# A change to a kernel

A Trainium2 kernel in raw Bass. Each change is traced through the code before it is run; then its result is given, and at the end why.

## The inputs

From the reference program:

~~~python
D_MODEL = 2048
BATCH = 1
SEQ = 512
DEPTH = 1
DEC_BATCH = 8
DEC_SEQ = 4
PAST_LEN = 2048
PAGE_SIZE = 128
D_MIX = D_MODEL
N_GROUPS = 4
D_GROUP = D_MIX // N_GROUPS
HEAD_DIM = 64
N_HEADS_FOX = D_GROUP // HEAD_DIM
N_HEADS_SB = D_GROUP // HEAD_DIM
POOL_WINDOWS = (2, 4, 8, 16)
POOL_MAX = max(POOL_WINDOWS)
POOL_CH = D_GROUP // len(POOL_WINDOWS)
CONV_W = 4
LRU_BLOCKS = 8
LRU_BLOCK_DIM = D_GROUP // LRU_BLOCKS
LRU_C = 8.0
D_FF = 4 * D_MODEL
D_IN = 9 * D_GROUP + N_HEADS_FOX
QBLOCK = 128
FORGET_BIAS = 2.0
EPS = 1e-6
kernel_name = 'hybrid_pool_rglru_fox_stickbreak_step'
~~~

The reference program's inputs, by name, type and shape:

~~~text
x_prompt: float32 [1, 512, 2048]
x_sample: float32 [8, 4, 2048]
cache_fox_kv: float32 [1, 160, 128, 2, 8, 64]
cache_fox_logf: float32 [1, 160, 128, 8]
cache_sb_kv: float32 [1, 160, 128, 2, 8, 64]
state_pool: float32 [1, 8, 15, 512]
state_conv: float32 [1, 8, 3, 512]
state_lru: float32 [1, 8, 512]
page_table: int32 [8, 16]
norm1_g: float32 [1, 2048]
w_in: float32 [1, 2048, 4616]
pool_w: float32 [1, 4, 128, 128]
pool_scale: float32 [1, 512]
conv_w: float32 [1, 4, 512]
conv_b: float32 [1, 512]
lru_wa: float32 [1, 8, 64, 64]
lru_ba: float32 [1, 512]
lru_wx: float32 [1, 8, 64, 64]
lru_bx: float32 [1, 512]
lru_lambda: float32 [1, 512]
fox_bf: float32 [1, 8]
fox_q_g: float32 [1, 64]
fox_k_g: float32 [1, 64]
out_g: float32 [1, 2048]
w_out: float32 [1, 2048, 2048]
norm2_g: float32 [1, 2048]
w_up: float32 [1, 2048, 8192]
w_down: float32 [1, 8192, 2048]
~~~

## The kernel

This version passes the check below. Parts that the changes do not touch are left out, as marked.

~~~python
from contextlib import ExitStack
import numpy as np
import concourse.bass as bass
from concourse import mybir
F32 = mybir.dt.float32
F32R = mybir.dt.float32r
I32 = mybir.dt.int32
ALU = mybir.AluOpType
ACT = mybir.ActivationFunctionType
AX_X = mybir.AxisListType.X
P = 128
D_MODEL, D_GROUP, D_FF = 2048, 512, 8192
SEQ, DEC_BATCH, DEC_SEQ = 512, 8, 4
NEW = DEC_BATCH * DEC_SEQ
TOK = SEQ + NEW
HALF = TOK // 2
PAGE, PAST = 128, 2048
PAGES = PAST // PAGE
POOL_PAGES = 160
HEADS, HEAD_DIM = 8, 64
PAIRS = HEADS // 2
KEYS = PAST + NEW
KT = D_MODEL // P
GT = D_GROUP // P
ROWS = 32
POOL_MAX, CONV_W = 16, 4
LRU_C = 8.0
EPS = 1e-6
MASKED = -1.0e30
CHUNK = 2048
IN_GROUPS, OUT_GROUPS, FF_CHUNKS = 9, 4, 16
C_IN = 1
C_OUT = C_IN + 4 * IN_GROUPS
C_MLP = C_OUT + 4 * OUT_GROUPS
CHUNKS = C_MLP + 8 * FF_CHUNKS
U_POOL, X_LRU, G_LRU, FQ, FK, FV, SQ, SK, SV = range(9)
Y_POOL, Y_LRU, Y_SB, Y_FOX = U_POOL, X_LRU, G_LRU, FQ
_W = [("norm1", 16), ("norm2", 16), ("out_g", 16), ("pool_scale", 4), ("conv_w", 16), ("conv_b", 4),
# ... lines 39 to 43 left out
N_PARAM = _at
_K = [("ident", P), ("ones", P), ("same_head", P), ("fox_mask", P), ("sb_mask", P),
# ... lines 46 to 50 left out
N_CONST = _at
def build_step(nc, xT, weights, params, consts, neg_head, neg_seq, pool_w, lru_w, state_pool,
# ... lines 53 to 55 left out
    BASE = 16512
    A_CONST = BASE
    A_RAW = A_CONST + 8192
    A_PROJ = A_RAW + 6 * CHUNK * 4
    SLOT = GT * TOK * 4
    A_ACT = A_PROJ + IN_GROUPS * SLOT
    A_END = 229344
    A_KEEP = A_END - 29824
    def at(name, shape, dt, offset):
        return nc.alloc_sbuf_tensor_at(name, shape, dt, offset=offset)
    class Region:
        def __init__(self, start, end):
            self.next, self.end = start, end
        def take(self, name, shape, dt=F32):
            size = int(np.prod(shape[1:])) * 4
            t = at(name, shape, dt, self.next)
            self.next += (size + 31) // 32 * 32
            assert self.next <= self.end, (name, self.next, self.end)
            return t
# ... lines 75 to 82 left out
    w_raw = [r.take(f"w_raw{i}", [P, CHUNK]) for i in range(2)]
    w_hi = [r.take(f"w_hi{i}", [P, CHUNK], F32R) for i in range(2)]
    w_lo = [r.take(f"w_lo{i}", [P, CHUNK], F32R) for i in range(2)]
    proj = at("proj", [P, IN_GROUPS, GT, TOK], F32, A_PROJ)
    act_hi = at("act_hi", [P, KT, TOK], F32R, A_ACT)
    act_lo = at("act_lo", [P, KT, TOK], F32R, A_ACT + KT * TOK * 4)
    x_in = at("x_in", [P, KT, TOK], F32, A_PROJ + 5 * SLOT)
    r = Region(A_PROJ, A_PROJ + SLOT)
    n1_tmp = [r.take(f"n1_tmp{i}", [P, TOK]) for i in range(4)]
    r = Region(A_KEEP, A_END)
    q_pad = [r.take(f"q_pad{x}", [P, DEC_BATCH, PAIRS, ROWS]) for x in range(2)]
    v_new = [r.take(f"v_new{x}", [NEW, D_GROUP]) for x in range(2)]
    k_new = [r.take(f"k_new{x}", [P, PAIRS, NEW]) for x in range(2)]
    log_decay = r.take("log_decay", [DEC_BATCH * HEADS, KEYS])
    neg_seq_sb = r.take("neg_seq_sb", [DEC_BATCH * HEADS, DEC_BATCH * P])
    neg_head_sb = r.take("neg_head_sb", [HEADS, HEADS * P])
    r = Region(A_ACT, A_KEEP)
    lx = r.take("lx", [P, GT, TOK])
    lr = r.take("lr", [P, GT, TOK])
# ... lines 102 to 110 left out
    seq_h = r.take("seq_h", [P, GT, DEC_BATCH, DEC_SEQ + 1])
    r = Region(A_KEEP, A_END)
    pool_w_sb = r.take("pool_w_sb", [P, GT, P])
    lru_w_sb = r.take("lru_w_sb", [P, 2, GT, P])
# ... lines 115 to 119 left out
    pool_d = [r.take(f"pool_d{i}", [P, TOK]) for i in range(2)]
    r = Region(A_ACT, A_KEEP)
    v_tok = [r.take(f"v_tok{x}", [P, GT, D_GROUP]) for x in range(2)]
    pf = [r.take(f"pf{i}", [P, SEQ]) for i in range(3)]
    ps = [r.take(f"ps{i}", [P, SEQ]) for i in range(2)]
    pa = [r.take(f"pa{i}", [P, SEQ]) for i in range(2)]
    pc = [r.take(f"pc{i}", [P, SEQ]) for i in range(2)]
    ptf = [r.take(f"ptf{i}", [P, SEQ]) for i in range(2)]
    pts = [r.take(f"pts{i}", [P, SEQ]) for i in range(2)]
    stat = r.take("stat", [P, 3, 4])
    c_prompt = r.take("c_prompt", [HEADS, SEQ])
    r = Region(A_PROJ + G_LRU * SLOT, A_PROJ + (G_LRU + 1) * SLOT)
    sq_tmp = [r.take(f"sq_tmp{i}", [P, TOK]) for i in range(2)]
    rs_tmp = [r.take(f"rs_tmp{i}", [P, TOK]) for i in range(2)]
    r = Region(A_PROJ + 4 * SLOT, A_KEEP)
    k_ring = r.take("k_ring", [P, 2, 4, PAIRS, PAGE])
    v_ring = r.take("v_ring", [P, PAGES, D_GROUP])
    s_fox = r.take("s_fox", [P, KEYS])
    s_z = r.take("s_z", [P, KEYS])
    s_l = r.take("s_l", [P, KEYS])
    s_r = r.take("s_r", [P, KEYS])
    p_t = r.take("p_t", [P, 2, 4, P])
    o_sb = r.take("o_sb", [P, P])
    q_now = [r.take(f"q_now{x}", [P, PAIRS, ROWS]) for x in range(2)]
    neg_now = r.take("neg_now", [DEC_BATCH * HEADS, P])
    dstat = r.take("dstat", [P, 4])
    hid_hi = at("hid_hi", [P, 2, GT, TOK], F32R, A_PROJ)
    hid_lo = at("hid_lo", [P, 2, GT, TOK], F32R, A_PROJ + 2 * SLOT)
    x_res = at("x_res", [P, KT, TOK], F32, A_PROJ + 4 * SLOT)
    r = Region(A_PROJ + 8 * SLOT, A_ACT)
    n2_tmp = [r.take(f"n2_tmp{i}", [P, TOK]) for i in range(4)]
    bank = ctx.enter_context(nc.psum_tensor("bank", [P, 8, 512], F32))
    def pair_of(n):
        q = n % 4
        return bank[:, 2 * q:2 * q + 2, 0:HALF]
    def cc(name, a=0, n=1):
        return const[:, CONST[name] + a:CONST[name] + a + n]
    ident, ones, same_head = cc("ident", 0, P), cc("ones", 0, P), cc("same_head", 0, P)
    def pcol(name, k=0):
        return par[:, PARAM[name] + k:PARAM[name] + k + 1]
    D_NBA, D_NBX, D_SPL, D_FQ = 0, 4, 8, 12
    D_LE = 16
    def sem(name):
        return ctx.enter_context(nc.semaphore(name))
# ... lines 164 to 215 left out
    outs = sem("outs")
    f_score, s_score = sem("f_score"), sem("s_score")
    f_max = sem("f_max")
    f_exp = sem("f_exp")
    f_prob, s_prob = sem("f_prob"), sem("s_prob")
    s_ln = sem("s_ln")
    s_diff = sem("s_diff")
    f_pt, s_pt = sem("f_pt"), sem("s_pt")
    f_ptsb, s_ptsb = sem("f_ptsb"), sem("s_ptsb")
    f_av, s_av = sem("f_av"), sem("s_av")
    f_y, s_y = sem("f_y"), sem("s_y")
    q_staged, s_staged = sem("q_staged"), sem("s_staged")
    k_loaded = [sem(f"k_loaded{i}") for i in range(2)]
    v_loaded = [sem(f"v_loaded{i}") for i in range(4)]
    ld_ready = sem("ld_ready")
    d_rinv = sem("d_rinv")
    d_sp = sem("d_sp")
    d_sum = sem("d_sum")
    d_score = sem("d_score")
    d_copied = sem("d_copied")
    d_max = sem("d_max")
    d_exp = sem("d_exp")
    d_ln = sem("d_ln")
    d_diff = sem("d_diff")
    d_wgt = sem("d_wgt")
    d_pt = sem("d_pt")
    d_ptsb = sem("d_ptsb")
    d_av = sem("d_av")
    d_o = sem("d_o")
    d_ot = sem("d_ot")
    d_y = sem("d_y")
    xr_in = sem("xr_in")
    sq_in = sem("sq_in")
    hid_h = sem("hid_h")
    hid_l = sem("hid_l")
    n_outs = [0]
    class Own:
        def __init__(self, eng, s):
            self.eng, self.s, self.n = eng, s, 0
        def then(self, ins):
            ins.then_inc(self.s, 1)
            self.n += 1
            return self.n
        def wait(self, n=None):
            self.eng.wait_ge(self.s, self.n if n is None else n)
    ENGINES = 5
    def end_stage(eng, n):
        eng.sem_inc(stage_end, 1)
        eng.wait_ge(stage_end, ENGINES * n)
    def load_chunk(sp, c0, i=0, step=0):
        if not (c0 < 2 and step == 0):
            sp.wait_ge(w_low, c0 - 1 + step * i)
        sp.dma_start(w_raw[c0 % 2][:], weights[bass.ds(c0 + step * i, 1)].rearrange("a p n -> (a p) n")
                     ).then_inc(w_loaded[c0 % 2], 16)
    def high_part(act, c0, i=0, step=0):
        act.wait_ge(w_loaded[c0 % 2], 16 * (c0 // 2 + 1) + 8 * step * i)
        if not (c0 < 2 and step == 0):
            act.wait_ge(strips, 4 * (c0 - 1) + 4 * step * i)
        nc.scalar.activation(w_hi[c0 % 2][:], w_raw[c0 % 2][:], ACT.Copy).then_inc(w_high, 1)
    def low_part(dve, c0, i=0, step=0):
        dve.wait_ge(w_high, c0 + 1 + step * i)
        nc.vector.tensor_tensor(w_lo[c0 % 2][:], w_raw[c0 % 2][:], w_hi[c0 % 2][:].bitcast(F32),
                                ALU.subtract).then_inc(w_low, 1)
    def multiply(pe, c0, rhs_hi, rhs_lo, first, last, i=0, step=0, tile0=None, split=None):
        if split:
            pe.wait_ge(a_low, split)
        pe.wait_ge(w_low, c0 + 1 + step * i)
        hi = w_hi[c0 % 2][:].rearrange("p (k n) -> p k n", k=4)
        lo = w_lo[c0 % 2][:].rearrange("p (k n) -> p k n", k=4)
        for m in range(4):
            n, per = tile0
# ... lines 287 to 291 left out
            for k in range(4):
                cols = slice(m * P, m * P + P)
                begin, end = first and k == 0, last and k == 3
                for h in range(2):
                    t = slice(h * HALF, h * HALF + HALF)
# ... lines 297 to 304 left out
    def square_tiles(act, src, t0, tiles, tmp, k0, ready):
        for t in tiles:
            k = k0 + t
            ready(act, t)
            if t >= t0 + 2:
                act.wait_ge(summed, k - 1)
            elif t0 > 0:
                act.wait_ge(a_low, k - 1)
            nc.scalar.activation(tmp[t % 2][:], src(t), ACT.Square).then_inc(squares, 1)
    def norm_act(act, own, src, jobs, tmp, k0, j0, ready, between=None, squared=False):
        for j, (t0, n) in enumerate(jobs):
            if not squared:
                square_tiles(act, src, t0, range(t0, t0 + n), tmp, k0, ready)
            if between:
                between()
            act.wait_ge(sums_out, j0 + j + 1)
            if t0 > 0:
                act.wait_ge(normed, k0 + t0)
            rs = tmp[3][:].rearrange("p (h t) -> p h t", h=2)
            nc.scalar.activation(rs, bank[:, 0:2, 0:HALF], ACT.Ln, scale=1.0 / (n * P), bias=EPS
                                 ).then_inc(own.s, 1)
            own.n += 1
            own.wait()
            nc.scalar.activation(rs, rs, ACT.Exp, scale=-0.5).then_inc(rstd, 1)
            for t in range(t0, t0 + n):
                act.wait_ge(normed, k0 + t + 1)
                nc.scalar.activation(act_hi[:, t], tmp[t % 2][:], ACT.Copy).then_inc(a_high, 1)
    def sum_tiles(dve, t0, tiles, tmp, k0):
        for t in tiles:
            dve.wait_ge(squares, k0 + t + 1)
            if t == t0:
                nc.vector.tensor_copy(tmp[2][:], tmp[t % 2][:]).then_inc(summed, 1)
            else:
                dve.wait_ge(summed, k0 + t)
                nc.vector.tensor_tensor(tmp[2][:], tmp[2][:], tmp[t % 2][:], ALU.add).then_inc(summed, 1)
    def norm_dve(dve, src, gain, jobs, tmp, k0, j0, between=None, summed_up=False):
        for j, (t0, n) in enumerate(jobs):
            if not summed_up:
                if j > 0:
                    dve.wait_ge(sums_out, j0 + j)
                sum_tiles(dve, t0, range(t0, t0 + n), tmp, k0)
            if between:
                between()
            dve.wait_ge(rstd, j0 + j + 1)
            dve.wait_ge(summed, k0 + t0 + n)
            def low(t):
                dve.wait_ge(a_high, k0 + t + 1)
                nc.vector.tensor_tensor(act_lo[:, t], tmp[t % 2][:], act_hi[:, t].bitcast(F32),
                                        ALU.subtract).then_inc(a_low, 1)
            for t in range(t0, t0 + n):
                if t >= t0 + 2:
                    dve.wait_ge(a_low, k0 + t - 1)
                nc.vector.scalar_tensor_tensor(out=tmp[t % 2][:], in0=src(t), scalar=gain(t), in1=tmp[3][:],
                                               op0=ALU.mult, op1=ALU.mult).then_inc(normed, 1)
                if t > t0:
                    low(t - 1)
            low(t0 + n - 1)
            dve.wait_ge(a_low, k0 + t0 + n)
    def norm_pe(pe, jobs, tmp, k0, j0):
        for j, (t0, n) in enumerate(jobs):
            pe.wait_ge(summed, k0 + t0 + n)
            if j0 + j > 0:
                pe.wait_ge(rstd, j0 + j)
            for h in range(2):
                ins = nc.tensor.matmul(bank[:, h, 0:HALF], ones, tmp[2][:, h * HALF:h * HALF + HALF],
                                       start=True, stop=True)
            ins.then_inc(sums_out, 1)
    NORM1 = [(0, KT)]
    NORMY = [(GT * g, GT) for g in range(4)]
    NORM2 = [(0, KT)]
    y_slot = [Y_POOL, Y_LRU, Y_FOX, Y_SB]
    def y_src(t):
        return proj[:, y_slot[t // GT], t % GT]
    T_OUT = 1 + 4 * IN_GROUPS
    T_MLP = T_OUT + 4 * OUT_GROUPS
    T_LAST = T_MLP + 20 * FF_CHUNKS - 16
    UNITS = 4 * HEADS
    block = ctx.enter_context(nc.Block())
    @block.sync
    def _(sp):
# ... lines 385 to 389 left out
        load_chunk(sp, 1)
        with sp.Fori(0, (C_OUT - 1) // 2) as i:
            load_chunk(sp, 2, i, 2)
            load_chunk(sp, 3, i, 2)
        load_chunk(sp, C_OUT + 1)
        end_stage(sp, 1)
        sp.dma_start(pool_w_sb[:], pool_w).then_inc(small_in, 16)
# ... lines 397 to 423 left out
        for b in range(DEC_BATCH):
            sp.dma_start(log_decay[HEADS * b:HEADS * b + HEADS, PAST + DEC_SEQ * b:PAST + DEC_SEQ * b + DEC_SEQ],
                         logit[:, SEQ + DEC_SEQ * b:SEQ + DEC_SEQ * b + DEC_SEQ]).then_inc(table_in, 16)
        sp.wait_ge(outs, 16 * n_outs[0])
        sp.wait_ge(table_in, 16 * 8)
        end_stage(sp, 3)
        sp.dma_start(ids[:], page_ids).then_inc(table_in, 16)
        sp.wait_ge(table_in, 16 * 9)
        def load_keys(b, x, cache, first):
            for blk in range(4):
                for j in range(4):
                    page = sp.value_load(ids[0:1, bass.ds(PAGES * b + 4 * blk + j, 1)], min_val=0, max_val=POOL_PAGES - 1)
                    if j == 0 and not (first and blk < 2):
                        sp.wait_ge(d_score, 10 * b + 5 * x + (blk - 1 if blk >= 2 else blk - 2))
                    sp.dma_start(k_ring[:, blk % 2, j].rearrange("p h k -> p (h k)"),
                                 cache[bass.ds(page, 1)].rearrange("a p n -> (a p) n")).then_inc(k_loaded[blk % 2], 16)
        load_keys(0, 0, fox_k, True)
        load_keys(0, 1, sb_k, False)
        with sp.Fori(1, DEC_BATCH) as b:
            load_keys(b, 0, fox_k, False)
            load_keys(b, 1, sb_k, False)
        end_stage(sp, 4)
        for q in range(4):
            sp.dma_start(x_res[:, 4 * q:4 * q + 4], xT[:, 4 * q:4 * q + 4]).then_inc(xr_in, 16)
        with sp.Fori(0, (CHUNKS - C_OUT - 2) // 2) as i:
            load_chunk(sp, C_OUT + 2, i, 2)
            load_chunk(sp, C_OUT + 3, i, 2)
        if (CHUNKS - C_OUT) % 2:
            load_chunk(sp, CHUNKS - 1)
        for q in range(4):
            sp.wait_ge(evac_b, 4 + T_LAST + 4 * (q + 1))
            sp.dma_start(y_out[:, 4 * q:4 * q + 4], x_res[:, 4 * q:4 * q + 4]).then_inc(outs, 16)
            n_outs[0] += 1
        sp.wait_ge(outs, 16 * n_outs[0])
    @block.gpsimd
    def _(pool):
        own = Own(pool, pool_own)
        pool.wait_ge(consts_in, 32)
        end_stage(pool, 1)
        PRE = POOL_MAX - 1
        own.then(nc.gpsimd.memset(psum_a[:, 0:POOL_MAX], 0.0))
        own.then(nc.gpsimd.memset(psum_b[:, 0:POOL_MAX], 0.0))
        pool.wait_ge(small_in, 16 * 5)
        nc.gpsimd.tensor_copy(ext_pool[:, :, :, PRE:],
                              proj[:, U_POOL, :, SEQ:].rearrange("p g (b t) -> p g b t", b=DEC_BATCH)
                              ).then_inc(ext_ready, 1)
        for g in range(GT):
            w = 2 ** (g + 1)
            u = proj[:, U_POOL, g]
            if g >= 2:
                pool.wait_ge(gate_mm, 8 + g - 1)
            d = pool_d[g % 2]
            own.wait()
            own.then(nc.gpsimd.tensor_copy(psum_a[:, POOL_MAX:], u[:, 0:SEQ]))
            own.wait()
            pool.wait_ge(ext_ready, 2)
            own.then(nc.gpsimd.tensor_copy(pseq_a[:], ext_pool[:, g]))
            a, b, sa, sb_ = psum_a, psum_b, pseq_a, pseq_b
# ... lines 482 to 497 left out
            own.wait()
            nc.gpsimd.tensor_tensor(d[:], d[:], u, ALU.subtract).then_inc(pool_diff, 1)
        pool.wait_ge(pool_diff, GT)
        end_stage(pool, 2)
        own.then(nc.gpsimd.memset(log_decay[:, PAST:], 0.0))
        for x in range(2):
            own.then(nc.gpsimd.memset(q_pad[x][:], 0.0))
        own.wait()
        pool.sem_inc(q_cleared, 1)
        pool.dma_start(idx[:], page_rows).then_inc(lf_gather, 16)
        pool.wait_ge(lf_gather, 16)
        own.then(nc.gpsimd.tensor_scalar(idx[:], idx[:], float(HEADS), par[0:DEC_BATCH * HEADS, PARAM["head_row"]:PARAM["head_row"] + 1],
                                         ALU.mult, ALU.add))
        own.wait()
        for j in range(PAGES):
            nc.gpsimd.indirect_dma_start(log_decay[:, PAGE * j:PAGE * j + PAGE], None, logf_cache,
                                         bass.IndirectOffsetOnAxis(ap=idx[:, j:j + 1], axis=0)).then_inc(lf_gather, 16)
        pool.wait_ge(lf_gather, 16 * (PAGES + 1))
        pool.sem_inc(lf_rows, 1)
        end_stage(pool, 3)
        def load_values(b, x, cache, first):
            for blk in range(4):
                for j in range(4):
                    page = pool.value_load(ids[0:1, bass.ds(PAGES * b + 4 * blk + j, 1)], min_val=0, max_val=POOL_PAGES - 1)
                    if j == 0 and not first:
                        pool.wait_ge(d_av, 10 * b + 5 * x + blk - 4)
                    pool.dma_start(v_ring[:, 4 * blk + j], cache[bass.ds(page, 1)].rearrange("a p n -> (a p) n")
                                 ).then_inc(v_loaded[blk], 16)
        def stage(b, first):
            if not first:
                pool.wait_ge(d_score, 10 * b - 5)
            nc.gpsimd.tensor_copy(q_now[0][:], q_pad[0][:, bass.ds(b, 1)].rearrange("p a h r -> p (a h) r")
                                  ).then_inc(q_staged, 1)
            nc.gpsimd.tensor_copy(neg_now[:], neg_seq_sb[:, bass.ds(b * P, P)]).then_inc(q_staged, 1)
            if not first:
                load_values(b - 1, 1, sb_v, False)
                pool.wait_ge(d_score, 10 * b)
            nc.gpsimd.tensor_copy(q_now[1][:], q_pad[1][:, bass.ds(b, 1)].rearrange("p a h r -> p (a h) r")
                                  ).then_inc(s_staged, 1)
            load_values(b, 0, fox_v, first)
        pool.wait_ge(table_in, 16 * 9)
        stage(0, True)
        with pool.Fori(1, DEC_BATCH) as b:
            stage(b, False)
        load_values(DEC_BATCH - 1, 1, sb_v, False)
        end_stage(pool, 4)
    @block.scalar
    def _(act):
        own = Own(act, act_own)
        def f(out, in_, func, **kw):
            return nc.scalar.activation(out, in_, func, **kw)
        act.sem_inc(evac_a, 4)
        act.wait_ge(consts_in, 32)
        def first_parts():
            high_part(act, 0)
            high_part(act, 1)
        norm_act(act, own, lambda t: x_in[:, t], NORM1, n1_tmp, 0, 0,
                 lambda e, t: e.wait_ge(x_loaded[t // 4], 16), first_parts)
        act.wait_ge(strips, 4)
        f(logit[:, 0:HALF], bank[0:HEADS, 0, 0:HALF], ACT.Copy).then_inc(evac_a, 1)
        high_part(act, 2)
        with act.Fori(0, IN_GROUPS) as g:
            for j in range(4):
                if j == 3:
                    for m in range(4):
                        act.wait_ge(strips, 4 * (C_IN + 3) + m + 1 + 16 * g)
                        f(proj[:, bass.ds(g, 1), m, 0:HALF].rearrange("p a t -> p (a t)"), pair_of(1 + m)[:, 0], ACT.Copy
                          ).then_inc(evac_a, 1)
                high_part(act, C_IN + j + 2, g, 4)
        act.wait_ge(evac_a, 4 + T_OUT)
        act.wait_ge(w_high, C_OUT + 2)
        end_stage(act, 1)
        e1 = derived[:, 16:20]
# ... lines 571 to 588 left out
        f(lm[:], lm[:], ACT.Sqrt).then_inc(mult_ready, 1)
        act.wait_ge(gelu_arg, 1)
        f(li[:], proj[:, G_LRU], ACT.Square).then_inc(gelu_in, 1)
        act.wait_ge(gelu_arg, 2)
        f(li[:], li[:], ACT.Tanh, scale=0.7978845608028654).then_inc(gelu_tanh, 1)
        act.wait_ge(src_out, 32)
        for g in range(GT):
            act.wait_ge(gate_mm, 8 + g + 1)
            f(proj[:, Y_POOL, g].rearrange("p (h t) -> p h t", h=2), pair_of(g), ACT.Copy,
              scale=pcol("pool_scale", g)).then_inc(gate_read, 1)
        act.wait_ge(gate_read, 12)
        end_stage(act, 2)
        lf_e = rs_tmp[0][0:HEADS]
        own.then(f(lf_e, logit[:], ACT.Abs, bias=par[0:HEADS, PARAM["fox_b"]:PARAM["fox_b"] + 1]))
        own.wait()
        own.then(f(lf_e, lf_e, ACT.Exp, scale=-1.0))
        own.wait()
        f(lf_e, lf_e, ACT.Ln, bias=1.0).then_inc(lf_ln, 1)
        act.wait_ge(new_lf, 1)
        def v_store(n):
            act.wait_ge(v_turned, n + 1)
            x, tt = divmod(n, 5)
            if tt < 4:
                f(v_tok[x][:, tt], bank[:, 4 + n % 4], ACT.Copy).then_inc(v_stored, 1)
            else:
                f(v_new[x][:], bank[0:NEW, 4 + n % 4], ACT.Copy).then_inc(v_stored, 1)
        for t in range(8):
            src = proj[:, (FQ, FK)[t // 4], t % 4]
            if t >= 2:
                act.wait_ge(head_sum, t - 1)
            f(sq_tmp[t % 2][:], src, ACT.Square).then_inc(head_sq, 1)
            v_store(t)
            act.wait_ge(head_sum, t + 1)
            if t >= 2:
                act.wait_ge(head_norm, t - 1)
            rs = rs_tmp[t % 2][:].rearrange("p (h t) -> p h t", h=2)
            own.then(f(rs, bank[:, 2 * (t % 2):2 * (t % 2) + 2, 0:HALF], ACT.Ln, scale=1.0 / HEAD_DIM, bias=EPS))
            own.wait()
            f(rs, rs, ACT.Exp, scale=-0.5).then_inc(head_rs, 1)
        v_store(8)
        v_store(9)
        nc.scalar.preload_act_table_set("natural_log_exp_and_others")
        for i in range(UNITS + 4):
            if i < UNITS:
                n = (i % 4 + 1) * P
                act.wait_ge(f_max, i + 1)
                if i >= 3:
                    act.wait_ge(f_pt, i - 2)
                f(pf[i % 3][:, 0:n], bank[:, i % 2, 0:n], ACT.Exp, bias=stat[:, i % 3, 0:1],
                  accum_out=stat[:, i % 3, 1:2]).then_inc(f_exp, 1)
                act.wait_ge(s_score, i + 1)
                if i >= 2:
                    act.wait_ge(s_prob, i - 1)
                a = pa[i % 2][:, 0:n]
# ... lines 643 to 654 left out
            if i >= 4:
# ... lines 656 to 658 left out
                act.wait_ge(s_av, k + 1)
                f(proj[o:o + HEAD_DIM, Y_SB, h // 2, P * q:P * q + P], bank[o:o + HEAD_DIM, 7, 0:P], ACT.Copy
                  ).then_inc(s_y, 1)
        act.wait_ge(s_y, UNITS)
        end_stage(act, 3)
        def fox_exp(b):
            act.wait_ge(d_max, b + 1)
            f(s_fox[:], s_fox[:], ACT.Exp, bias=dstat[:, 0:1], accum_out=dstat[:, 1:2]).then_inc(d_exp, 1)
        def sb_logs(b, base, per, first=False):
            act.wait_ge(d_copied, 10 * b + 10)
            s = act_own
            f(s_l[:], s_z[:], ACT.Abs).then_inc(s, 1)
            turn_store(b, 0, (0, 1), first)
            act.wait_ge(s, base + 1 + per)
            f(s_l[:], s_l[:], ACT.Exp, scale=-1.0).then_inc(s, 1)
            turn_store(b, 0, (2,), first)
            act.wait_ge(s, base + 2 + per)
            f(s_l[:], s_l[:], ACT.Ln, bias=1.0).then_inc(d_ln, 1)
            turn_store(b, 0, (3, 4), first)
        def sb_weights(b):
            act.wait_ge(d_diff, b + 1)
            f(s_z[:], s_z[:], ACT.Exp).then_inc(d_wgt, 1)
        def turn_store(b, x, groups, first=False):
            for g in groups:
                G = 10 * b + 5 * x + g
                act.wait_ge(d_pt, G + 1)
                if g >= 2:
                    act.wait_ge(d_av, G - 1)
                elif not first:
                    act.wait_ge(d_av, G - 2 * g)
                if g < 4:
                    f(p_t[:, g % 2], bank[:, 5 + g % 2].rearrange("p (j r) -> p j r", j=4), ACT.Copy).then_inc(d_ptsb, 1)
                else:
                    f(p_t[0:NEW, 0, 0], bank[0:NEW, 5, 0:P], ACT.Copy).then_inc(d_ptsb, 1)
        base = own.n
        fox_exp(0)
        sb_logs(0, base, 0, True)
        sb_weights(0)
        with act.Fori(1, DEC_BATCH) as b:
            fox_exp(b)
            turn_store(b - 1, 1, range(5))
            sb_logs(b, base, 2 * b)
            sb_weights(b)
        turn_store(DEC_BATCH - 1, 1, range(5))
        own.n = base + 2 * DEC_BATCH
        act.wait_ge(d_ptsb, 10 * DEC_BATCH)
        end_stage(act, 4)
        norm_act(act, own, y_src, NORMY, n2_tmp, KT, 1, lambda e, t: None)
        for g in range(OUT_GROUPS):
            for j in range(4):
                high_part(act, C_OUT + 4 * g + j + 2)
            square_tiles(act, lambda t: x_res[:, t], 0, range(4 * g, 4 * g + 4), n2_tmp, 2 * KT,
                         lambda e, t: e.wait_ge(evac_b, 4 + T_OUT + t + 1))
        norm_act(act, own, lambda t: x_res[:, t], NORM2, n2_tmp, 2 * KT, 5, None, squared=True)
        def up(c0, t0, h0_, slot, i=0, step=0):
            per = 20 * step // 8
            hp = step // 2
            for j in range(4):
                if j == 3:
                    def relu(m):
                        act.wait_ge(strips, 4 * (c0 + 3) + m + 1 + 4 * step * i)
                        if not (h0_ + m < 2 and step == 0):
                            act.wait_ge(sq_in, h0_ + m - 1 + hp * i)
                        r2 = n2_tmp[m % 2][:].rearrange("p (h t) -> p h t", h=2)
                        out = pair_of(t0 + m)
                        f(r2[:, 0], out[:, 0], ACT.Relu).then_inc(evac_a, 1)
                        f(r2[:, 1], out[:, 1], ACT.Relu).then_inc(evac_b, 1)
                    def high(m):
                        act.wait_ge(sq_in, h0_ + m + 1 + hp * i)
                        f(hid_hi[:, slot, m], n2_tmp[2 + m % 2][:], ACT.Copy).then_inc(hid_h, 1)
                    relu(0)
                    for m in range(1, 4):
                        relu(m)
                        high(m - 1)
                    high(3)
                if not (c0 + j + 2 >= CHUNKS and step == 0):
                    high_part(act, c0 + j + 2, i, step)
        def down(c0, i=0, step=0):
            for j in range(4):
                if not (c0 + j + 2 >= CHUNKS and step == 0):
                    high_part(act, c0 + j + 2, i, step)
        up(C_MLP, T_MLP, 0, 0)
# ... lines 741 to 749 left out
    def _(dve):
# ... lines 751 to 754 left out
        def first_parts():
            low_part(dve, 0)
            low_part(dve, 1)
# ... lines 758 to 769 left out
        dve.wait_ge(evac_b, 4 + T_OUT)
        dve.wait_ge(w_low, C_OUT + 2)
        end_stage(dve, 1)
        PRE = CONV_W - 1
# ... lines 774 to 790 left out
            def tap(k):
                return par[:, PARAM["conv_w"] + 4 * k + g:PARAM["conv_w"] + 4 * k + g + 1]
# ... lines 793 to 828 left out
        def by_seq(t):
            return t[:, :, SEQ:].rearrange("p g (b t) -> p g b t", b=DEC_BATCH)
# ... lines 831 to 836 left out
        def row(t):
            return t[:].rearrange("p g b t -> p (g b t)")
# ... lines 839 to 859 left out
        dve.wait_ge(lf_ln, 1)
        v.tensor_tensor(logit[:], sq_tmp[1][0:HEADS], rs_tmp[0][0:HEADS], ALU.subtract).then_inc(new_lf, 1)
        dve.wait_ge(new_lf, 1)
        v.tensor_tensor_scan(c_prompt[:], ones[0:HEADS, 0:1].to_broadcast([HEADS, SEQ]), logit[:, 0:SEQ], 0.0,
# ... lines 864 to 880 left out
        for i in range(UNITS + 4):
# ... lines 882 to 892 left out
            if 1 <= i <= UNITS:
# ... lines 894 to 906 left out
                own.wait()
                v.tensor_tensor(a, z, c, ALU.subtract).then_inc(s_diff, 1)
            if 3 <= i < UNITS + 3:
                k = i - 3
# ... lines 911 to 924 left out
        v.tensor_tensor_scan(log_decay[:], ones[0:n_rows, 0:1].to_broadcast([n_rows, KEYS]), log_decay[:], 0.0,
                             ALU.mult, ALU.add).then_inc(ld_ready, 1)
        def copy_scores(b, x, first=False):
            dst = (s_fox, s_z)[x]
            if not first:
                dve.wait_ge(d_pt, 10 * b + 5 * x - 5)
            for blk in range(5):
                dve.wait_ge(d_score, 10 * b + 5 * x + blk + 1)
                n = 512 if blk < 4 else NEW
                v.tensor_copy(dst[:, 512 * blk:512 * blk + n], bank[:, blk, 0:n]).then_inc(d_copied, 1)
            dve.wait_ge(d_copied, 10 * b + 5 * x + 5)
        def fox_max(b):
            v.tensor_reduce(dstat[:, 0:1], s_fox[:], AX_X, ALU.max, negate=True).then_inc(d_max, 1)
        def sb_sums(b):
            dve.wait_ge(d_ln, b + 1)
            v.scalar_tensor_tensor(out=s_l[:], in0=s_z[:], scalar=0.0, in1=s_l[:], op0=ALU.max, op1=ALU.add
                                   ).then_inc(d_sp, 1)
            dve.wait_ge(d_sp, b + 1)
            v.tensor_tensor_scan(s_r[:, ::-1], ones[:, 0:1].to_broadcast([P, KEYS]), s_l[:, ::-1], 0.0,
                                 ALU.mult, ALU.add).then_inc(d_sum, 1)
            dve.wait_ge(d_sum, b + 1)
            v.tensor_tensor(s_z[:], s_z[:], s_r[:], ALU.subtract).then_inc(d_diff, 1)
        def out_rows(b, x, first=False):
            u = 2 * b + x
            if x == 0:
                dve.wait_ge(d_exp, b + 1)
                v.reciprocal(dstat[:, 2:3], dstat[:, 1:2]).then_inc(d_rinv, 1)
                dve.wait_ge(d_rinv, b + 1)
            dve.wait_ge(d_av, 5 * u + 5)
            if not first:
                dve.wait_ge(d_ot, u)
            if x == 0:
                v.tensor_scalar(o_sb[:], bank[:, 7, 0:P], dstat[:, 2:3], None, ALU.mult).then_inc(d_o, 1)
            else:
                v.tensor_copy(o_sb[:], bank[:, 7, 0:P]).then_inc(d_o, 1)
        def out_features(b, x):
            dve.wait_ge(d_ot, 2 * b + x + 1)
            turned = bank[:, 7, P:2 * P].rearrange("p (a r) -> p a r", a=PAIRS)
            for h in range(2):
                o = HEAD_DIM * h
                v.tensor_copy(proj[o:o + HEAD_DIM, (Y_FOX, Y_SB)[x], :, bass.ds(SEQ + DEC_SEQ * b, DEC_SEQ)],
                              turned[o:o + HEAD_DIM, :, DEC_SEQ * h:DEC_SEQ * h + DEC_SEQ]).then_inc(d_y, 1)
        copy_scores(0, 0, True)
# ... lines 968 to 973 left out
            fox_max(b)
            out_features(b - 1, 0)
            out_rows(b - 1, 1)
            copy_scores(b, 1)
            out_features(b - 1, 1)
            sb_sums(b)
            out_rows(b, 0)
        out_features(DEC_BATCH - 1, 0)
        out_rows(DEC_BATCH - 1, 1)
        out_features(DEC_BATCH - 1, 1)
        dve.wait_ge(d_y, 4 * DEC_BATCH)
        end_stage(dve, 4)
        norm_dve(dve, y_src, lambda t: pcol("out_g", t), NORMY, n2_tmp, KT, 1)
        def add_to_x(c0, t0, first_tile, i=0, step=0):
            for m in range(4):
                n = t0 + m
                x = x_res[:, first_tile + m]
                dve.wait_ge(strips, 4 * c0 + m + 1 + 4 * step * i)
                dve.wait_ge(evac_b, n + 1 + step * 40 // 16 * i)
                for h, free in enumerate((evac_a, evac_b)):
                    t = slice(h * HALF, h * HALF + HALF)
                    v.tensor_tensor(x[:, t], x[:, t], pair_of(n)[:, h], ALU.add).then_inc(free, 1)
        dve.wait_ge(xr_in, 64)
        for g in range(OUT_GROUPS):
            c = C_OUT + 4 * g
            for j in range(4):
                if j == 3:
# ... lines 1001 to 1004 left out
        def up(c0, t0, h0_, slot, i=0, step=0):
            hp, per = step // 2, step * 40 // 16
            for j in range(4):
                if j == 3:
                    def square(m):
                        dve.wait_ge(evac_b, 4 + t0 + m + 1 + per * i)
                        if not (h0_ + m < 2 and step == 0):
                            dve.wait_ge(hid_l, h0_ + m - 1 + hp * i)
                        v.tensor_tensor(n2_tmp[2 + m % 2][:], n2_tmp[m % 2][:], n2_tmp[m % 2][:], ALU.mult
                                        ).then_inc(sq_in, 1)
                    def low(m):
                        dve.wait_ge(hid_h, h0_ + m + 1 + hp * i)
                        v.tensor_tensor(hid_lo[:, slot, m], n2_tmp[2 + m % 2][:], hid_hi[:, slot, m].bitcast(F32),
                                        ALU.subtract).then_inc(hid_l, 1)
                    square(0)
                    for m in range(1, 4):
                        square(m)
                        low(m - 1)
                    low(3)
                if not (c0 + j + 2 >= CHUNKS and step == 0):
                    low_part(dve, c0 + j + 2, i, step)
        def down(c0, t0, i=0, step=0):
            for j in range(4):
                add_to_x(c0 + j, t0 + 4 * j, 4 * j, i, step)
                if not (c0 + j + 2 >= CHUNKS and step == 0):
                    low_part(dve, c0 + j + 2, i, step)
        up(C_MLP, T_MLP, 0, 0)
# ... lines 1032 to 1040 left out
    def _(pe):
# ... lines 1042 to 1056 left out
        with pe.Fori(0, IN_GROUPS) as g:
            for j in range(4):
                multiply(pe, C_IN + j, act_hi[:, 4 * j:4 * j + 4], act_lo[:, 4 * j:4 * j + 4], j == 0, j == 3,
                         g, 4, (1, 4))
        pe.wait_ge(strips, 4 * C_OUT)
        end_stage(pe, 1)
        pe.wait_ge(small_in, 16 * 5)
# ... lines 1064 to 1078 left out
        def turn_values(n):
            x, tt = divmod(n, 5)
            if n >= 4:
                pe.wait_ge(v_stored, n - 3)
            rows = P if tt < 4 else NEW
            for ft in range(GT):
                ins = nc.tensor.transpose(bank[0:rows, 4 + n % 4, P * ft:P * ft + P],
                                          proj[:, (FV, SV)[x], ft, P * tt:P * tt + rows], ident)
            ins.then_inc(v_turned, 1)
# ... lines 1088 to 1103 left out
        def scores(i, x):
            h, q = divmod(i, 4)
            o, n = HEAD_DIM * (h % 2), P * (q + 1)
            s = bank[:, 2 * x + i % 2, 0:n]
            if x == 0:
                mm(s, neg_head_sb[:, P * h:P * h + P], c_prompt[:, 0:n], start=True, stop=False)
            mm(s, proj[o:o + HEAD_DIM, (FQ, SQ)[x], h // 2, P * q:P * q + P],
               proj[o:o + HEAD_DIM, (FK, SK)[x], h // 2, 0:n], start=(x == 1), stop=False)
            mm(s[:, P * q:n], ident, cc(("fox_mask", "sb_mask")[x], 0, P), start=False, stop=True
               ).then_inc((f_score, s_score)[x], 1)
        def turn(k, x):
            src, n = (pf[k % 3], ps[k % 2])[x], k % 4 + 1
            for j in range(n):
                ins = nc.tensor.transpose(bank[:, 4 + x, P * j:P * j + P], src[:, P * j:P * j + P], ident)
            ins.then_inc((f_pt, s_pt)[x], 1)
        def weigh(k, x):
            h, q = divmod(k, 4)
            o = HEAD_DIM * (h % 2)
            src = (ptf, pts)[x][k % 2]
            for j in range(q + 1):
                ins = mm(bank[o:o + HEAD_DIM, 6 + x, 0:P], v_tok[x][:, j, HEAD_DIM * h:HEAD_DIM * h + HEAD_DIM],
                         src[:, P * j:P * j + P], start=(j == 0), stop=(j == q))
            ins.then_inc((f_av, s_av)[x], 1)
# ... lines 1127 to 1155 left out
                weigh(k, 1)
        pe.wait_ge(s_av, UNITS)
        end_stage(pe, 3)
        def seq_scores(b, x, first=False):
            u = 2 * b + x
            if x == 0:
                pe.wait_ge(q_staged, 2 * b + 2)
            else:
                pe.wait_ge(s_staged, b + 1)
            for blk in range(5):
                n = 512 if blk < 4 else NEW
                if blk < 4:
                    pe.wait_ge(k_loaded[blk % 2], 128 * u + 64 * (blk // 2 + 1))
                if not first:
                    pe.wait_ge(d_copied, 5 * u + blk - 4)
                s = bank[:, blk, 0:n]
                if x == 0:
                    mm(s, neg_now[:], log_decay[:, 512 * blk:512 * blk + n], start=True, stop=False)
                for a in range(PAIRS):
                    rhs = k_ring[:, blk % 2, :, a] if blk < 4 else k_new[x][:, a]
                    ins = mm(bank[ROWS * a:ROWS * a + ROWS, blk, 0:n], q_now[x][:, a], rhs, start=(x == 1),
                             stop=(blk < 4))
                if blk == 4:
                    masks = cc(("fox_new", "sb_new")[x], 0, DEC_BATCH * NEW)
                    ins = mm(s, ident, masks[:, bass.ds(NEW * b, NEW)], start=False, stop=True)
                ins.then_inc(d_score, 1)
        def seq_turn(b, x, g, first):
            G = 10 * b + 5 * x + g
            if g >= 2:
                pe.wait_ge(d_ptsb, G - 1)
            elif not first:
                pe.wait_ge(d_ptsb, G - 2 * g)
            src = (s_fox, s_z)[x]
            if g < 4:
                for j in range(4):
                    c = PAGE * (4 * g + j)
                    ins = nc.tensor.transpose(bank[:, 5 + g % 2, P * j:P * j + P], src[:, c:c + PAGE], ident)
            else:
                ins = nc.tensor.transpose(bank[0:NEW, 5, 0:P], src[:, PAST:KEYS], ident)
            ins.then_inc(d_pt, 1)
        def seq_weigh(b, x, g, first):
            u = 2 * b + x
            if g < 4:
                pe.wait_ge(d_ptsb, 5 * u + g + (1 if g < 3 else 2))
                pe.wait_ge(v_loaded[g], 64 * (u + 1))
            if g == 0 and not first:
                pe.wait_ge(d_y, 2 * u)
            for j in range(4 if g < 4 else 1):
                for a in range(PAIRS):
                    rows, cols = slice(ROWS * a, ROWS * a + ROWS), slice(P * a, P * a + P)
                    if g < 4:
                        w, vals = p_t[:, g % 2, j, rows], v_ring[:, 4 * g + j, cols]
                    else:
                        w, vals = p_t[0:NEW, 0, 0, rows], v_new[x][:, cols]
                    ins = mm(bank[rows, 7, 0:P], w, vals, start=(g == 0 and j == 0), stop=(g == 4))
            ins.then_inc(d_av, 1)
        def seq_output(b, x, first=False):
            pe.wait_ge(*((d_exp, b + 1) if x == 0 else (d_wgt, b + 1)))
            seq_turn(b, x, 0, first)
            for g in range(1, 5):
                seq_turn(b, x, g, first)
                seq_weigh(b, x, g - 1, first)
            seq_weigh(b, x, 4, first)
        def turn_output(b, x):
            pe.wait_ge(d_o, 2 * b + x + 1)
            nc.tensor.transpose(bank[:, 7, P:2 * P], o_sb[:], ident).then_inc(d_ot, 1)
# ... lines 1222 to 1225 left out
        with pe.Fori(1, DEC_BATCH) as b:
            seq_scores(b, 0)
            turn_output(b - 1, 0)
            seq_output(b - 1, 1)
            seq_scores(b, 1)
            turn_output(b - 1, 1)
            seq_output(b, 0)
        turn_output(DEC_BATCH - 1, 0)
        seq_output(DEC_BATCH - 1, 1)
        turn_output(DEC_BATCH - 1, 1)
        pe.wait_ge(d_ot, 2 * DEC_BATCH)
        end_stage(pe, 4)
        norm_pe(pe, NORMY, n2_tmp, KT, 1)
        pe.wait_ge(rstd, 5)
        for g in range(OUT_GROUPS):
            for j in range(4):
                multiply(pe, C_OUT + 4 * g + j, act_hi[:, 4 * j:4 * j + 4], act_lo[:, 4 * j:4 * j + 4], j == 0, j == 3,
                         tile0=(T_OUT + 4 * g, 0), split=KT + 4 * (j + 1))
        norm_pe(pe, NORM2, n2_tmp, 2 * KT, 5)
        pe.wait_ge(rstd, 6)
        def up(c0, t0, i=0, step=0):
            for j in range(4):
                multiply(pe, c0 + j, act_hi[:, 4 * j:4 * j + 4], act_lo[:, 4 * j:4 * j + 4], j == 0, j == 3,
                         i, step, (t0, step * 40 // 16), split=2 * KT + 4 * (j + 1))
        def down(c0, t0, h0_, slot, i=0, step=0):
            pe.wait_ge(hid_l, h0_ + 4 + step // 2 * i)
            for j in range(4):
                multiply(pe, c0 + j, hid_hi[:, slot], hid_lo[:, slot], True, True, i, step,
                         (t0 + 4 * j, step * 40 // 16))
# ... lines 1255 to 1266 left out
    def put(name, a):
        c[:, CONST[name]:CONST[name] + a.shape[1]] = a
# ... lines 1269 to 1279 left out
    _, g, t = np.indices((P, GT, POOL_MAX))
# ... lines 1281 to 1288 left out
def kernel(**inputs):
# ... lines 1290 to 1292 left out
    def feature_major(x, lead):
        x = np.moveaxis(x, -1, 0)
        return np.ascontiguousarray(np.swapaxes(x.reshape((-1, P) + x.shape[1:]), 0, 1))
    x = np.concatenate([a["x_prompt"].reshape(SEQ, D_MODEL), a["x_sample"].reshape(NEW, D_MODEL)])
    def tiles(w, n):
        r, c = w.shape
        return w.reshape(r // 512, 4, P, c // n, n).transpose(3, 0, 2, 1, 4).reshape(c // n, r // 512, P, 4 * n)
# ... lines 1300 to 1309 left out
    weights = np.concatenate([logits, tiles(heads, 512).reshape(-1, P, CHUNK),
                              tiles(a["w_out"][0], 512).reshape(-1, P, CHUNK)] + mlp)
    def cols(v):
        return v.reshape(-1, P).T
    pad = np.zeros((P, 1), np.float32)
    pad[:HEADS, 0] = a["fox_bf"][0]
    head_row = (np.arange(P) % HEADS).astype(np.float32)[:, None]
    params = np.concatenate([
        cols(a["norm1_g"][0]), cols(a["norm2_g"][0]), cols(a["out_g"][0]), cols(a["pool_scale"][0]),
        cols(a["conv_w"][0]), cols(a["conv_b"][0]), cols(a["lru_ba"][0]), cols(a["lru_bx"][0]),
        cols(a["lru_lambda"][0]), np.tile(a["fox_q_g"][0], 2)[:, None], np.tile(a["fox_k_g"][0], 2)[:, None],
        pad, head_row], axis=1)
    assert params.shape == (P, N_PARAM)
    def block_diagonal(w):
        out = np.zeros((P, GT, P), np.float32)
        for n in range(8):
            o = 64 * (n % 2)
            out[o:o + 64, n // 2, o:o + 64] = w[n]
        return out
    def cache(c):
        c = c[0]
        k = c[:, :, 0].reshape(-1, PAGE, PAIRS, 2, HEAD_DIM).transpose(0, 3, 4, 2, 1).reshape(-1, P, PAIRS * PAGE)
        return np.ascontiguousarray(k), np.ascontiguousarray(c[:, :, 1].reshape(-1, PAGE, D_GROUP))
    fox_k, fox_v = cache(a["cache_fox_kv"])
    sb_k, sb_v = cache(a["cache_sb_kv"])
# ... lines 1335 to 1355 left out
    args = {k: nc.dram_tensor(k, v.shape, mybir.dt.from_np(v.dtype), kind="ExternalInput").ap() for k, v in arrays.items()}
    args |= {k: nc.dram_tensor(k, s, F32, kind="ExternalOutput").ap() for k, s in shapes.items()}
    build_step(nc, **args)
    got = run_bass_kernel_spmd(nc, [arrays], core_ids=[0]).results[0]
    def tokens_major(y):
        y = np.swapaxes(y, 0, 1)
        return np.moveaxis(y.reshape((-1,) + y.shape[2:]), 0, -1)
# ... lines 1363 to 1366 left out
    def new(v):
        return v[SEQ:].reshape((1, DEC_BATCH, DEC_SEQ) + v.shape[1:])
# ... lines 1369 to 1375 left out
~~~

## The check

Each version is built for the chip and then run in the instruction-level simulator with its race detector on. The run must end, and the outputs must be finite and agree with the reference within bounds. A version can fail by a data race, a semaphore race, a deadlock, NaN or inf, wrong values, a read of memory that it has not written, or a refusal by the build. The simulator fills memory that was never written with NaN and refuses most reads of bytes that still belong to an earlier tile.

## Change 1, to the kernel above

~~~diff
--- before.py
+++ after.py
@@ -132,11 +132,12 @@
     sq_tmp = [r.take(f"sq_tmp{i}", [P, TOK]) for i in range(2)]
     rs_tmp = [r.take(f"rs_tmp{i}", [P, TOK]) for i in range(2)]
     r = Region(A_PROJ + 4 * SLOT, A_KEEP)
-    k_ring = r.take("k_ring", [P, 2, 4, PAIRS, PAGE])
-    v_ring = r.take("v_ring", [P, PAGES, D_GROUP])
+    v_ring = [r.take(f"v_ring{x}", [P, PAGES, D_GROUP]) for x in range(2)]
     s_fox = r.take("s_fox", [P, KEYS])
     s_z = r.take("s_z", [P, KEYS])
     s_l = r.take("s_l", [P, KEYS])
+    r = Region(A_RAW, A_PROJ)
+    k_ring = r.take("k_ring", [P, 4, 4, PAIRS, PAGE])
     s_r = r.take("s_r", [P, KEYS])
     p_t = r.take("p_t", [P, 2, 4, P])
     o_sb = r.take("o_sb", [P, P])
@@ -225,8 +226,8 @@
     f_av, s_av = sem("f_av"), sem("s_av")
     f_y, s_y = sem("f_y"), sem("s_y")
     q_staged, s_staged = sem("q_staged"), sem("s_staged")
-    k_loaded = [sem(f"k_loaded{i}") for i in range(2)]
-    v_loaded = [sem(f"v_loaded{i}") for i in range(4)]
+    k_loaded = [sem(f"k_loaded{i}") for i in range(4)]
+    v_loaded = [[sem(f"v_loaded{x}_{i}") for i in range(4)] for x in range(2)]
     ld_ready = sem("ld_ready")
     d_rinv = sem("d_rinv")
     d_sp = sem("d_sp")
@@ -433,10 +434,10 @@
             for blk in range(4):
                 for j in range(4):
                     page = sp.value_load(ids[0:1, bass.ds(PAGES * b + 4 * blk + j, 1)], min_val=0, max_val=POOL_PAGES - 1)
-                    if j == 0 and not (first and blk < 2):
-                        sp.wait_ge(d_score, 10 * b + 5 * x + (blk - 1 if blk >= 2 else blk - 2))
-                    sp.dma_start(k_ring[:, blk % 2, j].rearrange("p h k -> p (h k)"),
-                                 cache[bass.ds(page, 1)].rearrange("a p n -> (a p) n")).then_inc(k_loaded[blk % 2], 16)
+                    if j == 0 and not first:
+                        sp.wait_ge(d_score, 10 * b + 5 * x + blk - 4)
+                    sp.dma_start(k_ring[:, blk, j].rearrange("p h k -> p (h k)"),
+                                 cache[bass.ds(page, 1)].rearrange("a p n -> (a p) n")).then_inc(k_loaded[blk], 16)
         load_keys(0, 0, fox_k, True)
         load_keys(0, 1, sb_k, False)
         with sp.Fori(1, DEC_BATCH) as b:
@@ -520,9 +521,9 @@
                 for j in range(4):
                     page = pool.value_load(ids[0:1, bass.ds(PAGES * b + 4 * blk + j, 1)], min_val=0, max_val=POOL_PAGES - 1)
                     if j == 0 and not first:
-                        pool.wait_ge(d_av, 10 * b + 5 * x + blk - 4)
-                    pool.dma_start(v_ring[:, 4 * blk + j], cache[bass.ds(page, 1)].rearrange("a p n -> (a p) n")
-                                 ).then_inc(v_loaded[blk], 16)
+                        pool.wait_ge(d_av, 10 * b + 5 * x + blk - 9)
+                    pool.dma_start(v_ring[x][:, 4 * blk + j], cache[bass.ds(page, 1)].rearrange("a p n -> (a p) n")
+                                 ).then_inc(v_loaded[x][blk], 16)
         def stage(b, first):
             if not first:
                 pool.wait_ge(d_score, 10 * b - 5)
@@ -530,16 +531,15 @@
                                   ).then_inc(q_staged, 1)
             nc.gpsimd.tensor_copy(neg_now[:], neg_seq_sb[:, bass.ds(b * P, P)]).then_inc(q_staged, 1)
             if not first:
-                load_values(b - 1, 1, sb_v, False)
                 pool.wait_ge(d_score, 10 * b)
             nc.gpsimd.tensor_copy(q_now[1][:], q_pad[1][:, bass.ds(b, 1)].rearrange("p a h r -> p (a h) r")
                                   ).then_inc(s_staged, 1)
             load_values(b, 0, fox_v, first)
+            load_values(b, 1, sb_v, first)
         pool.wait_ge(table_in, 16 * 9)
         stage(0, True)
         with pool.Fori(1, DEC_BATCH) as b:
             stage(b, False)
-        load_values(DEC_BATCH - 1, 1, sb_v, False)
         end_stage(pool, 4)
     @block.scalar
     def _(act):
@@ -598,6 +598,7 @@
               scale=pcol("pool_scale", g)).then_inc(gate_read, 1)
         act.wait_ge(gate_read, 12)
         end_stage(act, 2)
+        nc.scalar.preload_act_table_set("natural_log_exp_and_others")
         lf_e = rs_tmp[0][0:HEADS]
         own.then(f(lf_e, logit[:], ACT.Abs, bias=par[0:HEADS, PARAM["fox_b"]:PARAM["fox_b"] + 1]))
         own.wait()
@@ -627,7 +628,6 @@
             f(rs, rs, ACT.Exp, scale=-0.5).then_inc(head_rs, 1)
         v_store(8)
         v_store(9)
-        nc.scalar.preload_act_table_set("natural_log_exp_and_others")
         for i in range(UNITS + 4):
             if i < UNITS:
                 n = (i % 4 + 1) * P
@@ -1165,14 +1165,14 @@
             for blk in range(5):
                 n = 512 if blk < 4 else NEW
                 if blk < 4:
-                    pe.wait_ge(k_loaded[blk % 2], 128 * u + 64 * (blk // 2 + 1))
+                    pe.wait_ge(k_loaded[blk], 64 * (u + 1))
                 if not first:
                     pe.wait_ge(d_copied, 5 * u + blk - 4)
                 s = bank[:, blk, 0:n]
                 if x == 0:
                     mm(s, neg_now[:], log_decay[:, 512 * blk:512 * blk + n], start=True, stop=False)
                 for a in range(PAIRS):
-                    rhs = k_ring[:, blk % 2, :, a] if blk < 4 else k_new[x][:, a]
+                    rhs = k_ring[:, blk, :, a] if blk < 4 else k_new[x][:, a]
                     ins = mm(bank[ROWS * a:ROWS * a + ROWS, blk, 0:n], q_now[x][:, a], rhs, start=(x == 1),
                              stop=(blk < 4))
                 if blk == 4:
@@ -1197,14 +1197,14 @@
             u = 2 * b + x
             if g < 4:
                 pe.wait_ge(d_ptsb, 5 * u + g + (1 if g < 3 else 2))
-                pe.wait_ge(v_loaded[g], 64 * (u + 1))
+                pe.wait_ge(v_loaded[x][g], 64 * (b + 1))
             if g == 0 and not first:
                 pe.wait_ge(d_y, 2 * u)
             for j in range(4 if g < 4 else 1):
                 for a in range(PAIRS):
                     rows, cols = slice(ROWS * a, ROWS * a + ROWS), slice(P * a, P * a + P)
                     if g < 4:
-                        w, vals = p_t[:, g % 2, j, rows], v_ring[:, 4 * g + j, cols]
+                        w, vals = p_t[:, g % 2, j, rows], v_ring[x][:, 4 * g + j, cols]
                     else:
                         w, vals = p_t[0:NEW, 0, 0, rows], v_new[x][:, cols]
                     ins = mm(bank[rows, 7, 0:P], w, vals, start=(g == 0 and j == 0), stop=(g == 4))
~~~

### Trace

1. The diff, hunk by hunk.
   - Layout: `v_ring` becomes two tensors. `k_ring` grows to four blocks and moves with `s_r`, `p_t`, `o_sb`, `q_now`, `neg_now` and `dstat` to `Region(A_RAW, A_PROJ)`.
   - Semaphores: `k_loaded` has 4 and `v_loaded` has 2x4.
   - `load_keys`: block index `blk`, with one wait formula `10*b + 5*x + blk - 4`.
   - `load_values`: `v_ring[x]`, `v_loaded[x][blk]`, wait `d_av` at `10*b + 5*x + blk - 9`.
   - `stage`: the values of (b, 1) are loaded in stage b, and the trailing load is gone.
   - `preload_act_table_set` moves to the start of stage 3 on the scalar engine.
   - `seq_scores` and `seq_weigh` take the new indices and thresholds.

2. Space. A_RAW = 16512 + 8192 = 24704, and A_PROJ = 24704 + 49152 = 73856. SLOT = 8704, so A_PROJ + 4*SLOT = 108672. A_KEEP = 229344 - 29824 = 199520, which leaves 90848 bytes in the upper region. It holds 2 x 32768 + 3 x 8320 = 90496 bytes, 352 to spare. The lower region holds k_ring 32768, s_r 8320, p_t 4096, o_sb 512, q_now 1024, neg_now 512 and dstat 32 (16 rounded up), in all 47264 of 49152. Both asserts in `take` hold.

3. Key ring order. Can a key page land on a block still being read? Block blk of unit u = 2b+x is read by the matmul group that raises `d_score` to 5u+blk+1. The next unit's load waits for 5(u+1)+blk-4 = 5u+blk+1, the same number. At u=0, blk=0 this is 1; at u=14, blk=3 it is 74. PE waits `k_loaded[blk]` at 64(u+1), four DMAs of 16 each. The Trainium skill's DMA page warns that two in-flight loads sharing one semaphore can fill each other's count. Here the next four are issued only after a `d_score` that follows the wait on the previous four, so the count is exact.

4. Value rings. `v_ring[x]` block g is last read in (b-1, x), which raises `d_av` to 10(b-1)+5x+g+1 = 10b+5x+g-9. This equals the new wait: b=1, x=0, blk=0 gives 1; b=7, x=1, blk=3 gives 69. PE waits `v_loaded[x][g]` at 64(b+1), and each (x, g) gets four DMAs per b. The guard and the thresholds agree, the last batch being loaded inside `stage(7)`.

5. Does the new pool order block? In `stage(b)` the pool stages q_now[0] after `d_score` 10b-5 and q_now[1] after 10b. It then waits up to `d_av` 10b-1 for the last values of (b, 1). PE in trip b runs `seq_scores(b, 0)`, then `turn_output(b-1, 0)`, then `seq_output(b-1, 1)`, which raises `d_av` to 10b. These need `q_staged` 2b+2, already given, and values of (b-1, 1), loaded one stage earlier. For b=1, the pool waits `d_av` 9, and PE reaches it with values loaded in `stage(0)`. `seq_scores(b, 1)` needs `s_staged` b+1, given before the loads. No cycle appears at trips 1, 4 or 7, since each wait points to an earlier PE unit.

6. Activation table. The preload follows `end_stage(act, 2)`, after the Sqrt and Tanh. Printed stage-3 functions are Abs, Exp, Ln, Square and Copy. The named set holds exp and ln according to the skill's ScalarE page, which also lists copy and abs as filler everywhere. The builder places any missing load, so this is only a timing move.

7. Who owned A_RAW? `A_PROJ = A_RAW + 6 * CHUNK * 4` leaves exactly six buffers of 8192 bytes, and the printed lines take w_raw x2, w_hi x2 and w_lo x2. The opening of that region is left out, but the constants and sizes fit only this block. In that order w_raw is at offsets 0 to 16384, w_hi at 16384 to 32768, w_lo at 32768 to 49152. The new k_ring therefore covers w_raw and w_hi whole, and s_r covers w_lo[0] plus 128 bytes of w_lo[1]. The following tensors cover further parts of w_lo[1].

8. Is anything in those buffers alive during stage 4? C_OUT = 1 + 36 = 37. In stage 1 SP loads pairs up to 37 through the loop of 18 trips, then `load_chunk(sp, C_OUT + 1)` loads 38. ACT runs `high_part(act, C_IN + j + 2, g, 4)`, whose last trip g=8, j=3 gives 1+3+2+32 = 38, and then waits `act.wait_ge(w_high, C_OUT + 2)`, 39 chunks. DVE waits `dve.wait_ge(w_low, C_OUT + 2)`. So before the stage-1 barrier chunks 37 and 38 are already split, in w_hi[1]/w_lo[1] and w_hi[0]/w_lo[0].

9. Are they rebuilt after stage 4? SP's loop starts at `load_chunk(sp, C_OUT + 2, i, 2)`, chunk 39. ACT's printed loop starts at `high_part(act, C_OUT + 4 * g + j + 2)`, which is 39 at g=0, j=0. PE's first output multiply is chunk 37 with `pe.wait_ge(w_low, c0 + 1 + step * i)`, which is 38 and was met in stage 1. It takes `hi = w_hi[c0 % 2]` and `lo = w_lo[c0 % 2]`. Nothing printed writes 37 or 38 again, and high_part for 39 must wait `strips` 4*38, after PE has finished with 37.

10. What do the reads find? By then every w_hi byte was overwritten by key pages: k_ring blocks 2 and 3 occupy offsets 16384 to 32768. w_lo[0] holds the suffix sums of softplus from `s_r`. w_lo[1] holds its tail, transposed weights, staged queries and leftovers. All were written by DMA or an engine, or retain the old weight remainder, so they are finite. The first two of four k-chunks of output group 0 are thus multiplied by cache data instead of `w_out`. The sum goes into `x_res` tiles 0 to 3, which then pass through the second norm and MLP into `y_out`.

11. Could something report earlier? The overwrite follows `end_stage(sp, 3)`, and the later reads follow `end_stage(pe, 4)`. PE has consumed all key and value loads by then, so the accesses are ordered and no race arises. The tensors are placed by explicit offset with deliberate aliasing throughout, and the bytes are written, so an unwritten-memory stop is less natural. The F32R buffer read after an F32 write through another name is a small possibility of a refusal. Magnitudes of s_r, up to a few thousand, do not overflow fp32, and the norm rescales them.

12. Weighing. The rings, thresholds and space close. The certain fault on every schedule is that stage-4 buffers destroy the prefetched split chunks 37 and 38. It is ordered and finite, so it should surface as an output mismatch in `y_out`. Forecast: wrong values.

Verdict before the run: it gives wrong values (chance of passing: 3 in 100).

### Result

The version read memory that it had not written, or went out of bounds.

~~~text
RuntimeError: Attempt to read data for sbuf tensor w_hi1_58 (id: 15) accessed memory that's potentially conflicting with
  - k_ring_125 (line 65, 
~~~

## Trying a fix

Step 9 found this fault; step 10 forecast wrong values instead of a refusal. `w_hi1_58`, id 15, holds chunk 37. `k_ring_125` block 3 covers it; line 65 belongs to the `k_ring` entry, which is cut there. Chunks 37 and 38 need rebuilding after stage 4.

~~~diff
--- before.py
+++ after.py
@@ -250,4 +250,5 @@
     hid_h = sem("hid_h")
     hid_l = sem("hid_l")
+    w_again, h_again, l_again = sem("w_again"), sem("h_again"), sem("l_again")
     n_outs = [0]
     class Own:
@@ -445,6 +446,10 @@
             load_keys(b, 1, sb_k, False)
         end_stage(sp, 4)
+        for c in (C_OUT, C_OUT + 1):
+            sp.dma_start(w_raw[c % 2][:], weights[bass.ds(c, 1)].rearrange("a p n -> (a p) n")
+                         ).then_inc(w_again, 16)
         for q in range(4):
             sp.dma_start(x_res[:, 4 * q:4 * q + 4], xT[:, 4 * q:4 * q + 4]).then_inc(xr_in, 16)
+        sp.wait_ge(l_again, 2)
         with sp.Fori(0, (CHUNKS - C_OUT - 2) // 2) as i:
             load_chunk(sp, C_OUT + 2, i, 2)
@@ -704,4 +709,7 @@
         act.wait_ge(d_ptsb, 10 * DEC_BATCH)
         end_stage(act, 4)
+        act.wait_ge(w_again, 32)
+        for c in (C_OUT, C_OUT + 1):
+            f(w_hi[c % 2][:], w_raw[c % 2][:], ACT.Copy).then_inc(h_again, 1)
         norm_act(act, own, y_src, NORMY, n2_tmp, KT, 1, lambda e, t: None)
         for g in range(OUT_GROUPS):
@@ -984,4 +992,8 @@
         dve.wait_ge(d_y, 4 * DEC_BATCH)
         end_stage(dve, 4)
+        for n, c in enumerate((C_OUT, C_OUT + 1)):
+            dve.wait_ge(h_again, n + 1)
+            nc.vector.tensor_tensor(w_lo[c % 2][:], w_raw[c % 2][:], w_hi[c % 2][:].bitcast(F32),
+                                    ALU.subtract).then_inc(l_again, 1)
         norm_dve(dve, y_src, lambda t: pcol("out_g", t), NORMY, n2_tmp, KT, 1)
         def add_to_x(c0, t0, first_tile, i=0, step=0):
@@ -1238,4 +1250,5 @@
         norm_pe(pe, NORMY, n2_tmp, KT, 1)
         pe.wait_ge(rstd, 5)
+        pe.wait_ge(l_again, 2)
         for g in range(OUT_GROUPS):
             for j in range(4):
~~~

Both chunks are loaded and split again after the stage-4 barrier, replacing every byte of the weight buffers before PE reads them. Separate semaphores leave the old counts intact. SP waits for `l_again` at 2 before chunk 39 reuses `w_raw[1]`, and PE waits for it before chunk 37. The region totals do not change. Three more semaphores and another fault hidden behind the refusal are the remaining risks; a pass is likely. Chance of passing: 87 in 100.

The patched version passed the check.

The run bears out the cause and the patch, which was not run on a chip. It cures the fault: both chunks are restored before PE reads them, and the change stays whole. The stage-1 prefetch is still made but no longer used: its two loads and splits are done again after stage 4. No hunk was tested alone. The cause says "step 10 forecast wrong values"; step 12 did. That block 3 covers `w_hi[1]` rests on the left-out opening of the weight region. The matmuls of `multiply` are left out too, and the printed part of the message names no instruction; that the refused read is PE's for chunk 37 follows from the printed order.

## Why change 1 failed

The deciding rule is in the check: most reads of bytes that still belong to another tile are refused. Before the change `k_ring` started at `A_PROJ + 4 * SLOT`, above the weight buffers, so the prefetched chunks survived stage 4. By the code a chip would be harmed: half of output group 0's contraction would use cache data and scratch (not run).

The trace in hindsight. The cause in steps 8 to 10 is right; the class is wrong. Step 11 says "the bytes are written, so an unwritten-memory stop is less natural", and takes the deliberate aliasing as a reason for leniency. The check says the simulator also "refuses most reads of bytes that still belong to an earlier tile". Step 11 did mention a read after a write "through another name", but called a refusal only a small possibility and did not apply the ownership rule to it. The printed code answers: the last writes to the bytes of `w_hi[1]` go through `k_ring[:, blk, j]`, and no printed write through `w_hi[1]` comes between them and PE's read. With ordering settled and the owner wrong, the refusal comes at that read, before any output is compared, so step 12 ranked the later symptom first. The space sums, the ring waits and the chunk count of 39 recount correctly.

To carry over. When a buffer is moved onto bytes that other buffers use, find the next read of each old buffer and check that, after the last write through the moved buffer, every byte read is written again under the old buffer's name. If not, this simulator refuses most such reads before any value is compared, even though the bytes are written and ordered.
